# A change to a kernel

A Trainium2 kernel in raw Bass. Each change is traced through the code before it is run; then its result is given, and at the end why.

## The reference

~~~python
import math
import jax, jax.numpy as jnp
from jax import lax
import numpy as np
D_MODEL = 1024
BATCH = 1
SEQ = 1024
DEPTH = 2
N_MIXERS = 2
N_HEADS = 8
HEAD_DIM = 64
V_DIM = 2 * HEAD_DIM
Q_BLOCK = 128
ROPE_THETA = 10000.0
CONV_WIDTH = 3
D_FF = 2816
RMS_EPS = 1e-5
N_ATTN_LAYERS = (DEPTH + N_MIXERS - 1) // N_MIXERS
N_CONV_LAYERS = (DEPTH + N_MIXERS - 2) // N_MIXERS
kernel_name = 'hybrid_diffattn_shortconv_encoder'
def rms_norm(x, g):
    xf = x.astype(jnp.float32)
    y = xf * lax.rsqrt(jnp.mean(xf * xf, axis=-1, keepdims=True) + RMS_EPS)
    return (y * g.astype(jnp.float32)).astype(x.dtype)
def dwconv3(x, w):
    xp = jnp.pad(x, ((0, 0), (1, 1), (0, 0)))
    return xp[:, :-2] * w[0] + xp[:, 1:-1] * w[1] + xp[:, 2:] * w[2]
def rotary_cos_sin(positions, dim):
    inv_freq = ROPE_THETA ** (-jnp.arange(0, dim, 2, dtype=jnp.float32) / dim)
    ang = positions.astype(jnp.float32)[..., None] * inv_freq
    return jnp.cos(ang), jnp.sin(ang)
def apply_rotary(x, cos, sin):
    x1, x2 = jnp.split(x.astype(jnp.float32), 2, axis=-1)
    c = cos[:, :, None, :]
    s = sin[:, :, None, :]
    return jnp.concatenate([x1 * c - x2 * s, x2 * c + x1 * s], axis=-1).astype(x.dtype)
def diff_attention(h, positions, w_qkv, lq1, lk1, lq2, lk2, subln_g, w_o, lambda_init):
    B, S, _ = h.shape
    q, k, v = jnp.split(h @ w_qkv, 3, axis=-1)
    q = q.reshape(B, S, 2 * N_HEADS, HEAD_DIM)
    k = k.reshape(B, S, 2 * N_HEADS, HEAD_DIM)
    v = v.reshape(B, S, N_HEADS, V_DIM)
    cos, sin = rotary_cos_sin(positions, HEAD_DIM)
    q = apply_rotary(q, cos, sin) * (HEAD_DIM ** -0.5)
    k = apply_rotary(k, cos, sin)
    q = q.reshape(B, S, N_HEADS, 2, HEAD_DIM)
    k = k.reshape(B, S, N_HEADS, 2, HEAD_DIM)
    lq1f, lk1f = lq1.astype(jnp.float32), lk1.astype(jnp.float32)
    lq2f, lk2f = lq2.astype(jnp.float32), lk2.astype(jnp.float32)
    lam = jnp.exp(jnp.sum(lq1f * lk1f)) - jnp.exp(jnp.sum(lq2f * lk2f)) + lambda_init
    nb = S // Q_BLOCK
    qb = q.reshape(B, nb, Q_BLOCK, N_HEADS, 2, HEAD_DIM).transpose(1, 0, 2, 3, 4, 5)
    def attend(q_blk):
        s = jnp.einsum('bqhcd,bkhcd->bhcqk', q_blk, k, preferred_element_type=jnp.float32)
        p = jax.nn.softmax(s, axis=-1)
        a = p[:, :, 0] - lam * p[:, :, 1]
        return jnp.einsum('bhqk,bkhe->bqhe', a.astype(v.dtype), v)
    o = lax.map(attend, qb)
    o = o.transpose(1, 0, 2, 3, 4).reshape(B, S, N_HEADS, V_DIM)
    o = rms_norm(o, subln_g) * (1.0 - lambda_init)
    return o.reshape(B, S, N_HEADS * V_DIM) @ w_o
def short_conv_mixer(h, w_in, conv_w, w_out):
    b, c, u = jnp.split(h @ w_in, 3, axis=-1)
    return (b * dwconv3(c * u, conv_w)) @ w_out
def conv_ffn(h, w_up, conv_w, conv_b, w_down):
    u = dwconv3(h @ w_up, conv_w) + conv_b
    gate, val = jnp.split(u, 2, axis=-1)
    return (jax.nn.silu(gate) * val) @ w_down
def setup_inputs(seed: int = 0) -> dict:
    key = jax.random.key(seed)
    ks = jax.random.split(key, 24)
    def nrm(k, shape, scale):
        return jax.random.normal(k, shape, dtype=jnp.float32) * scale
    NA, NC, L = N_ATTN_LAYERS, N_CONV_LAYERS, DEPTH
    x = nrm(ks[0], (BATCH, SEQ, D_MODEL), 1.0)
    positions = jnp.broadcast_to(jnp.arange(SEQ, dtype=jnp.int32), (BATCH, SEQ))
    return {
        'x': x,
        'positions': positions,
        'attn_norm_g': 1.0 + nrm(ks[1], (NA, D_MODEL), 0.02),
        'attn_w_qkv': nrm(ks[2], (NA, D_MODEL, 3 * D_MODEL), D_MODEL ** -0.5),
        'attn_lambda_q1': nrm(ks[3], (NA, HEAD_DIM), 0.1),
        'attn_lambda_k1': nrm(ks[4], (NA, HEAD_DIM), 0.1),
        'attn_lambda_q2': nrm(ks[5], (NA, HEAD_DIM), 0.1),
        'attn_lambda_k2': nrm(ks[6], (NA, HEAD_DIM), 0.1),
        'attn_subln_g': 1.0 + nrm(ks[7], (NA, V_DIM), 0.02),
        'attn_w_o': nrm(ks[8], (NA, D_MODEL, D_MODEL), D_MODEL ** -0.5),
        'conv_norm_g': 1.0 + nrm(ks[9], (NC, D_MODEL), 0.02),
        'conv_w_in': nrm(ks[10], (NC, D_MODEL, 3 * D_MODEL), D_MODEL ** -0.5),
        'conv_w': nrm(ks[11], (NC, CONV_WIDTH, D_MODEL), CONV_WIDTH ** -0.5),
        'conv_w_out': nrm(ks[12], (NC, D_MODEL, D_MODEL), D_MODEL ** -0.5),
        'ffn_norm_g': 1.0 + nrm(ks[13], (L, D_MODEL), 0.02),
        'ffn_w_up': nrm(ks[14], (L, D_MODEL, 2 * D_FF), D_MODEL ** -0.5),
        'ffn_conv_w': nrm(ks[15], (L, CONV_WIDTH, 2 * D_FF), CONV_WIDTH ** -0.5),
        'ffn_conv_b': nrm(ks[16], (L, 2 * D_FF), 0.02),
        'ffn_w_down': nrm(ks[17], (L, D_FF, D_MODEL), D_FF ** -0.5),
        'final_norm_g': 1.0 + nrm(ks[18], (D_MODEL,), 0.02),
    }
def reference(x, positions, attn_norm_g, attn_w_qkv, attn_lambda_q1, attn_lambda_k1, attn_lambda_q2, attn_lambda_k2, attn_subln_g, attn_w_o, conv_norm_g, conv_w_in, conv_w, conv_w_out, ffn_norm_g, ffn_w_up, ffn_conv_w, ffn_conv_b, ffn_w_down, final_norm_g):
    for i in range(DEPTH):
        if i % N_MIXERS == 0:
            a = i // N_MIXERS
            lambda_init = 0.8 - 0.6 * math.exp(-0.3 * i)
            h = rms_norm(x, attn_norm_g[a])
            x = x + diff_attention(h, positions, attn_w_qkv[a], attn_lambda_q1[a], attn_lambda_k1[a],
                                   attn_lambda_q2[a], attn_lambda_k2[a], attn_subln_g[a], attn_w_o[a],
                                   lambda_init)
        else:
            c = i // N_MIXERS
            h = rms_norm(x, conv_norm_g[c])
            x = x + short_conv_mixer(h, conv_w_in[c], conv_w[c], conv_w_out[c])
        h = rms_norm(x, ffn_norm_g[i])
        x = x + conv_ffn(h, ffn_w_up[i], ffn_conv_w[i], ffn_conv_b[i], ffn_w_down[i])
    return rms_norm(x, final_norm_g)
_drawn_inputs = setup_inputs
def setup_inputs(seed=0):
    import zlib
    import numpy as np
    out = dict(_drawn_inputs(seed))
    spreads = {}
    factors = {'attn_lambda_q2': 35.789,
     'attn_subln_g': 2.86,
     'conv_norm_g': 2.721,
     'ffn_norm_g': 2.842,
     'ffn_conv_b': 2.929,
     'final_norm_g': 8.422}
    for name, (base, spread) in spreads.items():
        noise = np.random.default_rng([zlib.crc32(name.encode()), seed]).standard_normal(out[name].shape)
        drawn = base * np.exp(spread * noise) if base else spread * noise
        out[name] = __import__('jax').numpy.asarray(drawn.astype(out[name].dtype))
    for name, factor in factors.items():
        out[name] = (out[name] * factor).astype(out[name].dtype)
    return out
~~~

## The kernel

This version passes the check below. Parts that the changes do not touch are left out, as marked.

~~~python
from contextlib import ExitStack
import numpy as np
import concourse.bass as bass
from concourse import mybir
F32 = mybir.dt.float32
F32R = mybir.dt.float32r
I32 = mybir.dt.int32
ALU = mybir.AluOpType
ACT = mybir.ActivationFunctionType
AX_X = mybir.AxisListType.X
P = 128
D = 1024
S = 1024
KT = D // P
HALF = 512
# ... lines 16 to 18 left out
HEADS = 8
HD = 64
VD = 2 * HD
QT = S // P
EPS = 1e-5
# ... lines 24 to 36 left out
T_QKV = 0
T_WO = T_QKV + 3 * HEADS
# ... lines 39 to 43 left out
def wait(eng, sem, value):
    if isinstance(value, int) and value <= 0:
        return
    eng.wait_ge(sem, value)
def build(nc, x_in, positions, weights, params_in, consts_in, lams_in, out):
    ctx = ExitStack()
    with ctx:
        def sb(name, shape, dt=F32, stack=ctx):
            return stack.enter_context(nc.sbuf_tensor(name, shape, dt))
        def sem(name):
            return ctx.enter_context(nc.semaphore(name))
# ... lines 55 to 57 left out
        X = sb("X", [P, KT, S])
        XGh = sb("XGh", [P, KT, S], F32R)
        XGl = sb("XGl", [P, KT, S], F32R)
        Wraw = sb("Wraw", [P, 2, 1024])
        Wh = sb("Wh", [P, 2, 1024], F32R)
        Wl = sb("Wl", [P, 2, 1024], F32R)
        R = sb("R", [P, S])
        acc = sb("acc", [P, S])
        sq = sb("sq", [P, 2, S])
        cu = sb("cu", [P, S + 2])
        par = sb("par", [P, N_PARAM])
        con = sb("con", [P, N_CONST])
        ones = sb("ones", [P, P])
        lam = sb("lam", [P, 8])
# ... lines 72 to 78 stand in the diff
        with ExitStack() as two:
            Hh = sb("Hh", [P, 2, S], F32R, two)
            Hl = sb("Hl", [P, 2, S], F32R, two)
            rawg = sb("rawg", [P, S + 2], F32, two)
            rawv = sb("rawv", [P, S + 2], F32, two)
            Tg = sb("Tg", [P, S], F32, two)
            Tv = sb("Tv", [P, 2, S], F32, two)
# ... lines 86 to 95 left out
        V = [XGh[:, 6, :], XGh[:, 7, :]]
# ... lines 97 to 109 left out
        def slot(s):
            return PS[:, s * 1024:(s + 1) * 1024]
        def gcol(norm, kt):
            return par[:, C_NORM + norm * KT + kt:C_NORM + norm * KT + kt + 1]
        w_in = [sem("w_in0"), sem("w_in1")]
        w_hi, w_lo = sem("w_hi"), sem("w_lo")
        x_in_sem = [sem(f"x_in{k}") for k in range(KT)]
        x_again = [sem(f"x_again{k}") for k in range(2)]
        first_in = [sem("k_first"), sem("q_first"), sem("v_first")]
        small_in, ones_set, pos_in = sem("small_in"), sem("ones_set"), sem("pos_in")
# ... lines 120 to 126 stand in the diff
        vt_done, vt_out, q_out, k_out = sem("vt_done"), sem("vt_out"), sem("q_out"), sem("k_out")
        q_st, k_st, v_st = sem("q_stored"), sem("k_stored"), sem("v_stored")
        tab, sin_done = sem("rotary_tables"), sem("sin_done")
        lam_sum, lam_exp, lam_done = sem("lam_sum"), sem("lam_exp"), sem("lam_done")
        land_in = [sem(f"landed{r}") for r in range(5)]
        kh_made, kl_made, qh_made, ql_made = sem("kh_made"), sem("kl_made"), sem("qh_made"), sem("ql_made")
        vh_made, vl_made = sem("vh_made"), sem("vl_made")
        s_done, nb_done, e_done = sem("s_done"), sem("nb_done"), sem("e_done")
        inv_done, co_done, a_done, t_done = sem("inverse_done"), sem("coef_done"), sem("a_done"), sem("t_done")
        ah_made, al_made = sem("ah_made"), sem("al_made")
        s0sq_done, dg_done = sem("s0sq_done"), sem("dg_done")
        pv_half = sem("pv_half")
        pv_done, o_copied, o_sq, ss_done = sem("pv_done"), sem("o_copied"), sem("o_squared"), sem("ss_done")
        ln_done, z_done, o_scaled = sem("ln_done"), sem("z_done"), sem("o_scaled")
        yh_made, yl_made = sem("yh_made"), sem("yl_made")
        dense_done = [sem("dense0_done"), sem("dense1_done")]
        c_done, c_free, cu_made, ct_mid, ct_made = (sem("conv_mm_done"), sem("conv_mm_free"), sem("cu_made"),
                                                    sem("ct_mid"), sem("ct_made"))
        cy_made, cyh, cyl, c_pad = sem("cy_made"), sem("cyh_made"), sem("cyl_made"), sem("conv_pad")
        F = [{k: sem(f"f{l}_{k}") for k in ("done", "free", "mid", "tap", "conv", "silu", "h", "hh", "hl", "pad")}
             for l in range(2)]
        block = ctx.enter_context(nc.Block())
        def load_tile(eng, n, s):
            wait(eng, w_lo, n - 1)
            eng.dma_start(Wraw[:, s, :], weights[bass.ds(n, 1)].rearrange("a p n -> p (a n)")).then_inc(w_in[s], 16)
        def split_hi(act, n_half, s, done, jobs):
            wait(act, done, jobs)
            act.wait_ge(w_in[s], 16 * (n_half + 1))
            act.activation(Wh[:, s, :], Wraw[:, s, :], ACT.Copy).then_inc(w_hi, 1)
        def split_lo(pool, n, s):
            pool.wait_ge(w_hi, n + 1)
            pool.tensor_tensor(Wl[:, s, :], Wraw[:, s, :], Wh[:, s, :].bitcast(F32), ALU.subtract).then_inc(w_lo, 1)
        def products(pe, ps, wh, wl, mh, ml, first, last):
            for w, m, begin in ((wh, mh, first), (wh, ml, False), (wl, mh, False)):
                for h in range(2):
                    ins = pe.matmul(ps[:, h * HALF:(h + 1) * HALF], w, m[:, h * HALF:(h + 1) * HALF],
                                    start=begin, stop=last and w is wl)
            return ins
        def full_job(pe, n, s, ps_slot, mh, ml, done, ready=None):
            pe.wait_ge(w_lo, n + 1)
            for kt in range(KT):
                if ready is not None:
                    pe.wait_ge(ready[0], kt + 1)
                    pe.wait_ge(ready[1], kt + 1)
                c = slice(kt * P, (kt + 1) * P)
                ins = products(pe, slot(ps_slot), Wh[:, s, c], Wl[:, s, c], mh[:, kt, :], ml[:, kt, :],
# ... lines 173 to 179 stand in the diff
            ins.then_inc(N[n]["sum"], 1)
        def x_ready(eng, n, kt):
            if n == 0:
# ... lines 183 to 213 stand in the diff
            return par[:, k:k + 1] if is_first(g) else par[:, bass.ds(g * 16 + k, 1)]
        def conv_col(ft, c):
            return par[:, bass.ds(ft * 3 + (C_CONV + c), 1)]
        def lagged(q, first, tail):
            return (not first or q >= 0) and (not tail or q < QT)
        def on(q, first, tail):
            return q % 2 == 0 and lagged(q, first, tail)
        def run_steps(eng, step, last):
            for ii in range(QT):
                step(0, ii, first=True, parity=0)
            with eng.Fori(0, HEADS // 2 - 1) as pair:
# ... lines 225 to 241 left out
        def _(sp):
            sp.dma_start(X[:, 0, :], x_in[0]).then_inc(x_in_sem[0], 16)
            sp.dma_start(par[:, :], params_in).then_inc(small_in, 16)
            sp.dma_start(con[:, :], consts_in).then_inc(small_in, 16)
            load_tile(sp, 0, 0)
            sp.dma_start(lams, lams_in.partition_broadcast(P)).then_inc(small_in, 16)
            for kt in range(1, KT):
# ... lines 249 to 255 stand in the diff
            def load_part(dst, dram, h, c, landed):
                for half in range(2):
                    sp.dma_start(dst[half * HD:(half + 1) * HD, :],
                                 dram[bass.ds(h, 1), c * HD:(c + 1) * HD, :].rearrange("a p n -> p (a n)")
# ... lines 260 to 273 left out
            sp.wait_ge(N[0]["r"], 1)
# ... lines 275 to 309 left out
            sp.wait_ge(kl_made, 2 * HEADS)
            sp.wait_ge(ql_made, 4 * HEADS)
            sp.dma_start(X[:, 4:8, :], x_in[4:8].rearrange("k p n -> p k n")).then_inc(x_again[1], 16)
            sp.wait_ge(t_done, HEADS * QT)
            sp.dma_start(X[:, 0:4, :], x_in[0:4].rearrange("k p n -> p k n")).then_inc(x_again[0], 16)
# ... lines 315 to 317 left out
            for kt in range(KT):
                sp.wait_ge(final_out, kt + 1)
                sp.dma_start(out[kt], X[:, kt, :]).then_inc(stored, 16)
            sp.wait_ge(stored, 16 * KT)
        @block.tensor
        def _(pe):
            def v_transpose(h):
                pe.wait_ge(v_out, h + 1)
                wait(pe, vt_out, h)
                for t in range(KT):
                    ins = pe.transpose(slot(3)[:, t * P:(t + 1) * P], v_res[:, t * P:(t + 1) * P], ident)
                ins.then_inc(vt_done, 1)
            def qkv_pair(pair, first):
                for a in range(2):
                    h = pair * 2 + a
                    n = pair * 6 + a * 3
# ... lines 334 to 348 stand in the diff
            with pe.Fori(1, HEADS // 2) as pair:
                qkv_pair(pair, False)
            def scores(h, i, q, parity):
                for c in range(2):
# ... lines 353 to 356 left out
                    wait(pe, e_done, 2 * i + c - 1)
                    for half in range(2):
# ... lines 359 to 361 left out
                        ins = pe.matmul(slot(c)[:, cols], qs, Kl[parity][c][:, cols], start=False, stop=True)
                    ins.then_inc(s_done, 1)
            def transposes(i, q):
                pe.wait_ge(a_done, i + 1)
                wait(pe, al_made, i)
                for t in range(KT):
                    ins = pe.transpose(slot(2)[:, t * P:(t + 1) * P], P1[q % 4][:, t * P:(t + 1) * P], ident)
                ins.then_inc(t_done, 1)
            def values(h, u, quarter, part):
                b = quarter % 2
                if part == 0:
                    pe.wait_ge(al_made, 2 * u + 2)
                    wait(pe, o_sq, u)
                if quarter == 0:
                    pe.wait_ge(vl_made, 2 * h + part + 1)
                for t in range(4 * part, 4 * part + 4):
                    c = slice(t * P, (t + 1) * P)
                    for w, m in ((0, Ah[b]), (0, Al[b]), (1, Ah[b])):
                        first, last = t == 0 and w == 0 and m is Ah[b], t == KT - 1 and w == 1
                        ins = pe.matmul(slot(3)[:, 0:2 * P], V[w][:, c], m[:, t, :], start=first, stop=last)
                ins.then_inc((pv_half, pv_done)[part], 1)
            def subln_sum(u, quarter):
                pe.wait_ge(o_sq, u + 1)
                pe.wait_ge(dg_done, 2 * u + 2)
                wait(pe, ln_done, u)
                pe.matmul(slot(3)[:, HALF:HALF + 2 * P], ones[:, :], osq, start=True, stop=False)
                for t in range(2):
                    b = 2 * quarter + t
# ... lines 390 to 395 stand in the diff
                    scores(h, i, ii, parity)
                if lagged(ii - 2, first, tail):
                    transposes(i - 2, (ii - 2) % QT)
                if on(ii - 6, first, tail):
                    subln_sum(h * 4 + (ii - 6) // 2, (ii - 6) // 2 % 4)
                if on(ii - 4, first, tail):
# ... lines 402 to 407 stand in the diff
            run_steps(pe, step, 12)
            def dense(d, base):
                def pair_of(pair):
                    for a in range(2):
# ... lines 412 to 422 stand in the diff
                def up(g, j, first=False):
                    if not first:
                        pe.wait_ge(f["free"], up_job(g, j, first) - 3)
                    full_job(pe, up_tile(g, j, first) + base, j % 2, j, XGh, XGl, f["done"],
                             (N[norm]["hi"], N[norm]["lo"]) if first and j == 0 else None)
                def last_down_ahead():
                    pe.wait_ge(f["hh"], 2 * LAST + 1)
                    pe.wait_ge(f["hl"], 2 * LAST + 1)
                    pe.wait_ge(w_lo, base + down_tile(LAST, 0, True) + 1)
# ... lines 432 to 435 left out
                def down(g, final=False):
# ... lines 437 to 440 left out
                    for m in range(KT):
                        d, s = m // 4, (m // 4 + (0 if final else 1)) % 2
                        if m % 4 == 0:
                            pe.wait_ge(w_lo, base + down_tile(g, d, final) + 1)
                        ps = (m + (0 if final else 1)) % 4
                        if final and m >= 4:
                            pe.wait_ge(N[norm + 1]["x"], m - 3)
                        else:
                            pe.wait_ge(f["free"], down_job(g, m, final) - 3)
                        for k in ((1,) if final and m < 4 else (0, 1)):
                            c = slice((2 * (m % 4) + k) * P, (2 * (m % 4) + k + 1) * P)
                            ins = products(pe, slot(ps), Wh[:, s, c], Wl[:, s, c], Hh[:, k, :], Hl[:, k, :],
                                           k == 0, k == 1)
                        ins.then_inc(f["done"], 1)
                pe.wait_ge(N[norm]["x"], KT - 1)
                up(0, 0, True)
# ... lines 457 to 463 stand in the diff
                    down(g - 1)
                    for j in (1, 2, 3):
                        up(g, j)
                down(LAST, True)
            ffn(0, T_FFN0, 1)
            def conv_pair(pair, first):
                for a in range(2):
                    for j in range(3):
                        n = pair * 6 + a * 3 + j
                        wait(pe, c_free, n - 2)
# ... lines 474 to 477 left out
            pe.wait_ge(N[2]["x"], KT - 1)
# ... lines 479 to 485 left out
            square_sum(pe, 4)
        @block.scalar
        def _(act):
            def w_hi_static(n, done=None, jobs=0):
# ... lines 490 to 500 stand in the diff
                    for j in range(3):
# ... lines 502 to 514 stand in the diff
            for pair in range(HEADS // 2):
                qkv_pair(pair, pair == 0)
                if pair == 1:
                    for c in range(2):
                        act.wait_ge(first_in[0], 64)
                        act.activation(Kh[0][c], land_first[c], ACT.Copy).then_inc(kh_made, 1)
# ... lines 521 to 528 left out
            def k_hi(h, parity, c):
# ... lines 530 to 532 left out
                act.activation(Kh[parity][c], land[c], ACT.Copy).then_inc(kh_made, 1)
            def q_hi(h, c, part):
# ... lines 535 to 538 left out
                act.activation(Q_later[c][:, cols], land[2 + c][:, cols], ACT.Copy, scale=-SCALE).then_inc(qh_made, 1)
            def v_hi(h, part):
                cols = slice(part * HALF, (part + 1) * HALF)
                wait(act, (pv_half, pv_done)[part], 4 * h)
                act.wait_ge(*((first_in[2], 16) if is_first(h) else (land_in[4], 16 * h)))
                act.activation(V[0][:, cols], land[4][:, cols], ACT.Copy).then_inc(vh_made, 1)
            def step(h, ii, first=False, tail=False, parity=0):
# ... lines 546 to 553 left out
                if not tail:
                    act.wait_ge(nb_done, 2 * i + 1)
                    wait(act, a_done, i - 1)
                    act.activation(P0[ii % 2], slot(0), ACT.Exp, bias=nb[:, 2 * (ii % 2):2 * (ii % 2) + 1],
                                   scale=-1.0, accum_out=rsum[:, 0, ii:ii + 1]).then_inc(e_done, 1)
                    act.wait_ge(nb_done, 2 * i + 2)
                    wait(act, t_done, i - 3)
                    act.activation(P1[ii % 4], slot(1), ACT.Exp, bias=nb[:, 2 * (ii % 2) + 1:2 * (ii % 2) + 2],
                                   scale=-1.0, accum_out=rsum[:, 1, ii:ii + 1]).then_inc(e_done, 1)
# ... lines 563 to 568 left out
                if on(ii - 5, first, tail):
# ... lines 570 to 572 left out
                    act.activation(osb, slot(3)[:, 0:2 * P], ACT.Copy, scale=lam[:, 5:6]).then_inc(o_copied, 1)
                    wait(act, ss_done, u)
                    act.activation(osq, slot(3)[:, 0:2 * P], ACT.Square).then_inc(o_sq, 1)
                if on(ii - 8, first, tail):
                    u, uq = h * 4 + (ii - 8) // 2, (ii - 8) // 2
                    act.wait_ge(o_scaled, u + 1)
                    act.activation(Yh[:, bass.ds(h + uq // 4, 1), uq % 4 * 2 * P:(uq % 4 + 1) * 2 * P], ot3, ACT.Copy
                                   ).then_inc(yh_made, 1)
# ... lines 581 to 592 left out
            def dense(d, base, norm):
                for kt in range(KT):
                    w_hi_static(base + kt + 2, dense_done[d], kt + 1)
                    norm_act(act, norm, kt)
            dense(0, T_WO, 1)
            def ffn(l, base, norm):
                f = F[l]
                def split_next(t_half, s, jobs):
                    split_hi(act, base // 2 + t_half, s, f["done"], jobs)
                def up(g, j, first):
# ... lines 603 to 610 stand in the diff
                        wait(act, f["h"], 2 * g + ht)
                        dst = Tg[:, :]
                    else:
                        wait(act, f["hl"], 2 * g + ht - 1)
                        dst = Tv[:, ht, :]
                    act.activation(dst, raws[kind][:, 1:S + 1], ACT.Identity, bias=ffn_col(l, g, ht, kind, 3),
                                   scale=ffn_col(l, g, ht, kind, 1)).then_inc(f["mid"], 1)
# ... lines 618 to 620 left out
                    else:
                        act.wait_ge(f["h"], 2 * g + ht + 1)
                        act.activation(Hh[:, ht, :], Tv[:, ht, :], ACT.Copy).then_inc(f["hh"], 1)
# ... lines 624 to 631 left out
                for m in range(KT):
                    if m % 4 == 3 and norm < 3:
                        w_hi_static(base + down_tile(LAST, m // 4, True) + 2, f["done"], down_job(LAST, m, True) + 1)
                    norm_act(act, norm + 1, m)
            ffn(0, T_FFN0, 1)
            def conv_pair(pair, first):
                for a in range(2):
                    ft = pair * 2 + a
# ... lines 640 to 647 stand in the diff
                    act.wait_ge(cy_made, ft + 1)
                    act.activation(Yh[:, bass.ds(ft, 1), :], sq[:, 0:1, :], ACT.Copy).then_inc(cyh, 1)
            conv_pair(0, True)
            with act.Fori(1, KT // 2) as pair:
# ... lines 652 to 665 stand in the diff
            for c in range(2):
                pr = cu[:, 4 * HD + c * HD:4 * HD + (c + 1) * HD]
                dve.tensor_tensor(pr, lams[:, 2 * c * HD:(2 * c + 1) * HD], lams[:, (2 * c + 1) * HD:(2 * c + 2) * HD],
                                  ALU.mult).then_inc(lam_sum, 1)
                dve.wait_ge(lam_sum, 2 * c + 1)
                dve.reduce_sum(lam[:, c:c + 1], pr, axis=AX_X).then_inc(lam_sum, 1)
            dve.tensor_scalar(lam[:, 5:6], par[:, C_SUBG:C_SUBG + 1], 1.0 - LAMBDA_INIT, None, ALU.mult
                              ).then_inc(lam_done, 1)
            dve.wait_ge(pos_in, 16)
            ang, k_ = sin_r, cos_r
            tabled(1, dve.tensor_scalar(ang, rot_a.bitcast(I32), con[:, C_FREQ:C_FREQ + 1], None, ALU.mult))
            tabled(2, dve.tensor_scalar(k_, ang, 1.0 / (2.0 * np.pi), MAGIC, ALU.mult, ALU.add))
            tabled(3, dve.tensor_scalar(k_, k_, -MAGIC, None, ALU.add))
# ... lines 679 to 690 stand in the diff
                                     op0=ALU.add, op1=ALU.subtract).then_inc(lam_done, 1)
            tabled(11, dve.tensor_tensor(cos_r, cos_r, R[:, :], ALU.mult))
            tabled(12, dve.scalar_tensor_tensor(out=sin_r, in0=sin_r, scalar=con[:, C_SIGN:C_SIGN + 1], in1=R[:, :],
                                                op0=ALU.mult, op1=ALU.mult))
            def rotate(n_done, n_rot, ps_slot, res, out_sem, h, st_sem, before, count):
                dve.wait_ge(qkv_done, n_done)
                wait(dve, before, count)
                dve.tensor_tensor(rot_a, slot(ps_slot), cos_r, ALU.mult).then_inc(rot_sum, 1)
                for q in range(4):
                    o, i = slice(32 * q, 32 * q + 32), slice(32 * (q ^ 1), 32 * (q ^ 1) + 32)
                    ins = dve.tensor_tensor(rot_b[o], slot(ps_slot)[i], sin_r[o], ALU.mult)
                ins.then_inc(rot_read, 1)
                dve.wait_ge(rot_sum, n_rot)
                dve.wait_ge(rot_read, n_rot)
                wait(dve, st_sem, h * 16)
                dve.tensor_tensor(res, rot_a, rot_b, ALU.add).then_inc(out_sem, 1)
            def qkv_head(h):
                dve.wait_ge(qkv_done, 3 * h + 1)
                wait(dve, vt_done, h)
                dve.tensor_tensor(v_res, slot(0), R[:, :], ALU.mult).then_inc(v_out, 1)
                rotate(3 * h + 2, 2 * h + 1, 1, q_res, q_out, h, q_st, k_out, h)
                rotate(3 * h + 3, 2 * h + 2, 2, k_res, k_out, h, k_st, q_out, h + 1)
            def q_lo(h, c, part, src):
                up, cols = slice(HD, P), slice(part * HALF, (part + 1) * HALF)
                dve.wait_ge(qh_made, 4 * h + 2 * part + c + 1)
                dst = Q_of(h)[c][up, cols]
                dve.scalar_tensor_tensor(out=dst, in0=src[c][up, cols], scalar=-SCALE, in1=dst.bitcast(F32),
                                         op0=ALU.mult, op1=ALU.subtract).then_inc(ql_made, 1)
# ... lines 719 to 727 left out
            def minimum(i, ii, c):
                b = 2 * (ii % 2) + c
                dve.wait_ge(s_done, 2 * i + c + 1)
                dve.tensor_reduce(nb[:, b:b + 1], slot(c), axis=AX_X, op=ALU.min).then_inc(nb_done, 1)
            def step(h, ii, first=False, tail=False, parity=0):
# ... lines 733 to 735 left out
                if lagged(ii - 1, first, tail):
                    dve.wait_ge(e_done, 2 * i)
                    wait(dve, co_done, 2 * i - 2)
                    dve.reciprocal(coef[:, 0:1], rsum[:, 1, (ii - 1) % QT:(ii - 1) % QT + 1]).then_inc(inv_done, 1)
                if not tail:
                    minimum(i, ii, 1)
                if lagged(ii - 1, first, tail):
                    q = (ii - 1) % QT
                    dve.wait_ge(co_done, 2 * i)
                    dve.scalar_tensor_tensor(out=P1[q % 4], in0=P1[q % 4], scalar=coef[:, 3:4],
                                             in1=P0[q % 2], op0=ALU.mult, op1=ALU.add).then_inc(a_done, 1)
                if lagged(ii - 2, first, tail):
# ... lines 748 to 750 left out
                    dve.tensor_tensor(Al[q // 2 % 2][:, :, cols], slot(2).rearrange("p (t n) -> p t n", n=P),
# ... lines 752 to 755 left out
                    q_lo(h + 1, ii - 5, 0, land[2:4])
            run_steps(dve, step, 9)
            def add_and_norm(kt, ps_slot, done, jobs, norm):
                dve.wait_ge(done, jobs)
# ... lines 760 to 765 stand in the diff
                add_and_norm(kt, kt % 2, dense_done[0], kt + 1, 1)
            norm_lo(dve, 1, KT - 1)
            def ffn(l, norm):
                f = F[l]
                for t in (rawg, rawv):
                    dve.memset(t[:, 0:1], 0.0)
                    ins = dve.memset(t[:, S + 1:S + 2], 0.0)
                ins.then_inc(f["pad"], 1)
                dve.wait_ge(f["pad"], 1)
                norm_r(dve, norm)
                def up(g, j, first):
                    kind, ht = j % 2, j // 2
                    dve.wait_ge(f["done"], up_job(g, j, first) + 1)
                    raw = raws[kind]
                    dve.tensor_tensor(raw[:, 1:S + 1], slot(j), R[:, :], ALU.mult).then_inc(f["free"], 1)
                    T = Tg[:, :] if kind == 0 else Tv[:, ht, :]
                    dve.wait_ge(f["mid"], 4 * g + j + 1)
                    dve.scalar_tensor_tensor(out=T, in0=raw[:, 0:S], scalar=ffn_col(l, g, ht, kind, 0), in1=T,
                                             op0=ALU.mult, op1=ALU.add).then_inc(f["tap"], 1)
                    dve.wait_ge(f["tap"], 4 * g + j + 1)
                    dve.scalar_tensor_tensor(out=T, in0=raw[:, 2:S + 2], scalar=ffn_col(l, g, ht, kind, 2), in1=T,
                                             op0=ALU.mult, op1=ALU.add).then_inc(f["conv"], 1)
                    if kind == 1:
                        dve.wait_ge(f["conv"], 4 * g + j + 1)
                        dve.wait_ge(f["silu"], 2 * g + ht + 1)
                        dve.tensor_tensor(T, Tg[:, :], T, ALU.mult).then_inc(f["h"], 1)
# ... lines 792 to 796 left out
                with dve.Fori(1, GROUPS) as g:
                    up(g, 0, False)
                    for m in range(KT):
                        dve.wait_ge(f["done"], down_job(g - 1, m, False) + 1)
                        dve.tensor_tensor(X[:, m, :], slot((m + 1) % 4), X[:, m, :], ALU.add).then_inc(f["free"], 1)
                    for j in (1, 2, 3):
                        up(g, j, False)
                for m in range(KT):
                    add_and_norm(m, m % 4, f["done"], down_job(LAST, m, True) + 1, norm + 1)
                if norm < 3:
                    norm_lo(dve, norm + 1, KT - 1)
            ffn(0, 1)
            dve.memset(cu[:, 0:1], 0.0)
            dve.memset(cu[:, S + 1:S + 2], 0.0).then_inc(c_pad, 1)
            dve.wait_ge(c_pad, 1)
            norm_r(dve, 2)
            def conv_tile(ft):
                n = ft * 3
                c_t, u_t, T = acc[:, :], sq[:, 0, :], sq[:, 1, :]
                dve.wait_ge(c_done, n + 1)
                dve.tensor_tensor(c_t, slot(0), R[:, :], ALU.mult).then_inc(c_free, 1)
                dve.wait_ge(c_done, n + 2)
                wait(dve, cyl, ft)
                dve.tensor_tensor(u_t, slot(1), R[:, :], ALU.mult).then_inc(c_free, 1)
                dve.wait_ge(c_free, n + 2)
                dve.tensor_tensor(cu[:, 1:S + 1], c_t, u_t, ALU.mult).then_inc(cu_made, 1)
                dve.wait_ge(ct_mid, ft + 1)
                for e, (off, tap) in enumerate(((0, 0), (2, 2))):
                    dve.scalar_tensor_tensor(out=T, in0=cu[:, off:off + S], scalar=conv_col(ft, tap), in1=T,
                                             op0=ALU.mult, op1=ALU.add).then_inc(ct_made, 1)
                    dve.wait_ge(ct_made, 2 * ft + e + 1)
                dve.wait_ge(c_done, n + 3)
                dve.tensor_tensor(c_t, slot(2), R[:, :], ALU.mult).then_inc(c_free, 1)
                dve.wait_ge(c_free, n + 3)
                dve.tensor_tensor(u_t, T, c_t, ALU.mult).then_inc(cy_made, 1)
                dve.wait_ge(cyh, ft + 1)
                dve.tensor_tensor(Yl[:, bass.ds(ft, 1), :], sq[:, 0:1, :], Yh[:, bass.ds(ft, 1), :].bitcast(F32),
                                  ALU.subtract).then_inc(cyl, 1)
            conv_tile(0)
            with dve.Fori(1, KT) as ft:
                conv_tile(ft)
            for kt in range(KT):
# ... lines 839 to 854 stand in the diff
                pool.tensor_tensor(Kl[parity][c], src[c], Kh[parity][c].bitcast(F32), ALU.subtract).then_inc(kl_made, 1)
            def v_lo(h, part):
                cols = slice(part * HALF, (part + 1) * HALF)
# ... lines 858 to 860 left out
            for begin, end in ((1, 7), (7, T_WO // 2 + 1)):
# ... lines 862 to 868 left out
            def step(h, ii, first=False, tail=False, parity=0):
                i = h * QT + ii
                if lagged(ii - 1, first, tail):
                    q = (ii - 1) % QT
                    pool.wait_ge(inv_done, i)
                    pool.tensor_tensor(coef[:, 1:2], coef[:, 0:1], lam[:, 4:5], ALU.mult).then_inc(co_done, 1)
                    pool.wait_ge(co_done, 2 * i - 1)
                    wait(pool, a_done, i - 1)
                    pool.tensor_tensor(coef[:, 3:4], coef[:, 1:2], rsum[:, 0, q:q + 1], ALU.mult).then_inc(co_done, 1)
                    wait(pool, dg_done, i - 1)
# ... lines 879 to 881 left out
                    wait(pool, ss_done, h * 4 + (ii - 9) // 2 + 2)
                    pool.tensor_tensor(dg[:, q * P:(q + 1) * P], con[:, C_EPSI:C_EPSI + P],
                                       coef[:, 2:3].to_broadcast([P, P]), ALU.mult).then_inc(dg_done, 1)
                if on(ii - 9, first, tail):
                    u, uq = h * 4 + (ii - 9) // 2, (ii - 9) // 2
                    dst = bass.ds(h + uq // 4, 1), slice(uq % 4 * 2 * P, (uq % 4 + 1) * 2 * P)
                    pool.wait_ge(yh_made, u + 1)
                    pool.tensor_tensor(Yl[:, dst[0], dst[1]], ot3, Yh[:, dst[0], dst[1]].bitcast(F32), ALU.subtract
                                       ).then_inc(yl_made, 1)
                if on(ii - 7, first, tail):
                    u = h * 4 + (ii - 7) // 2
                    pool.wait_ge(z_done, u + 1)
                    wait(pool, yl_made, u)
                    pool.tensor_tensor(ot, osb, z, ALU.mult).then_inc(o_scaled, 1)
                if tail:
# ... lines 897 to 899 left out
                if ii in (5, 6) and not is_last(h):
                    k_lo(h + 1, 1 - parity, ii - 5, land)
            run_steps(pool, step, 15)
# ... lines 903 to 909 stand in the diff
                        split_lo(pool, pair * 2 + a, a)
                for m in range(KT):
# ... lines 912 to 918 stand in the diff
                for a in range(2):
                    split_lo(pool, pair * 2 + a, a)
            dense(T_COUT, 3)
            ffn(T_FFN1, 3)
def _up_tiles(w):
    n = w.shape[1] // P
    return w.reshape(KT, P, n, P).transpose(2, 1, 0, 3).reshape(n, P, D)
def _down_tiles(w):
    return w.reshape(GROUPS, 2, P, 2, 4, P).transpose(0, 3, 2, 4, 1, 5).reshape(GROUPS, 2, P, D)
# ... lines 928 to 934 left out
def kernel(x, positions, attn_norm_g, attn_w_qkv, attn_lambda_q1, attn_lambda_k1, attn_lambda_q2, attn_lambda_k2,
# ... lines 936 to 959 left out
    ins = {
# ... lines 961 to 972 left out
~~~

## The check

Each version is built for the chip and then run in the instruction-level simulator with its race detector on. The run must end, and the outputs must be finite and agree with the reference within bounds. A version can fail by a data race, a semaphore race, a deadlock, NaN or inf, wrong values, a read of memory that it has not written, or a refusal by the build. The simulator fills memory that was never written with NaN and refuses most reads of bytes that still belong to an earlier tile. The race detector takes semaphore waits and drains, with what follows from them, as order. Queue order serves between TensorE's matmuls and transposes, except in the row-tile case below; on another engine it does not order a compute instruction's write after an earlier compute instruction's read, whatever the distance. It also counts as data races, when nothing orders them, two engines on one PSUM bank and 32-partition quadrant, reads included; two matmuls from different row tiles of one tiling mode into one bank and quadrant; and two Pool instructions in which different Q7 cores both read or both write the same 16 partitions, the cores being counted from each operand's start partition. A wait on an engine's compute instruction covers its earlier compute instructions. Most reads of SBUF or PSUM bytes last written under another tensor's name are refused, padding included.

## Change 1, to the kernel above

~~~diff
--- before.py
+++ after.py
@@ -72,7 +72,6 @@
         nb = sb("nb", [P, 4])
         rsum = sb("rsum", [P, 2, QT])
         coef = sb("coef", [P, 4])
-        epsb = sb("epsb", [P, 1])
         with ExitStack() as one:
             Yh = sb("Yh", [P, KT, S], F32R, one)
             Yl = sb("Yl", [P, KT, S], F32R, one)
@@ -120,7 +119,7 @@
         lam_ch = sem("lam_ch")
         stored = sem("stored")
         N = [dict(x=sem(f"n{n}_x_final"), hi=sem(f"n{n}_hi"), lo=sem(f"n{n}_lo"), sq=sem(f"n{n}_sq"),
-                  used=sem(f"n{n}_sq_used"), sum=sem(f"n{n}_sum"), root=sem(f"n{n}_root"), r=sem(f"n{n}_r"))
+                  used=sem(f"n{n}_sq_used"), sum=sem(f"n{n}_sum"), read=sem(f"n{n}_sum_read"), r=sem(f"n{n}_r"))
              for n in range(5)]
         final_out = sem("final_out")
         qkv_done, v_out, rot_read, rot_sum = sem("qkv_done"), sem("v_out"), sem("rot_read"), sem("rot_sum")
@@ -173,7 +172,7 @@
                                kt == 0, kt == KT - 1)
             ins.then_inc(done, 1)
         def square_sum(pe, n):
-            pe.wait_ge(N[n]["used"], KT)
+            pe.wait_ge(N[n]["used"], KT - 1)
             for h in range(2):
                 ins = pe.matmul(slot(3)[:, h * HALF:(h + 1) * HALF], ones[:, :], acc[:, h * HALF:(h + 1) * HALF],
                                 start=True, stop=True)
@@ -183,31 +182,32 @@
                 eng.wait_ge(x_in_sem[kt], 16)
             else:
                 eng.wait_ge(N[n]["x"], kt + 1)
+        def norm_hi(act, n, kt):
+            x_ready(act, n, kt)
+            act.activation(XGh[:, kt, :], X[:, kt, :], ACT.Copy, scale=gcol(n, kt)).then_inc(N[n]["hi"], 1)
+        def norm_square(act, n, kt):
+            x_ready(act, n, kt)
+            wait(act, N[n]["used"], kt - 2)
+            dst = acc[:, :] if kt == 0 else sq[:, kt % 2, :]
+            act.activation(dst, X[:, kt, :], ACT.Square).then_inc(N[n]["sq"], 1)
         def norm_act(act, n, kt):
-            x_ready(act, n, kt)
             if n < 4:
-                act.activation(XGh[:, kt, :], X[:, kt, :], ACT.Copy, scale=gcol(n, kt)).then_inc(N[n]["hi"], 1)
-            wait(act, N[n]["used"], kt - 1)
-            act.activation(sq[:, kt % 2, :], X[:, kt, :], ACT.Square).then_inc(N[n]["sq"], 1)
+                norm_hi(act, n, kt)
+            norm_square(act, n, kt)
         def norm_lo(dve, n, kt):
             dve.wait_ge(N[n]["hi"], kt + 1)
             dve.scalar_tensor_tensor(out=XGl[:, kt, :], in0=X[:, kt, :], scalar=gcol(n, kt),
                                      in1=XGh[:, kt, :].bitcast(F32), op0=ALU.mult, op1=ALU.subtract
                                      ).then_inc(N[n]["lo"], 1)
-        def norm_sum(pool, n, kt):
-            pool.wait_ge(N[n]["sq"], kt + 1)
-            if kt == 0:
-                ins = pool.tensor_copy(acc[:, :], sq[:, 0, :])
-            else:
-                pool.wait_ge(N[n]["used"], kt)
-                ins = pool.tensor_tensor(acc[:, :], acc[:, :], sq[:, kt % 2, :], ALU.add)
-            ins.then_inc(N[n]["used"], 1)
-        def norm_root(act, n):
-            act.wait_ge(N[n]["sum"], 1)
-            act.activation(sq[:, 0, :], slot(3), ACT.Sqrt, bias=epsb[:, 0:1], scale=1.0 / D).then_inc(N[n]["root"], 1)
+        def norm_sum(eng, n, kt):
+            eng.wait_ge(N[n]["sq"], kt + 1)
+            wait(eng, N[n]["used"], kt - 1)
+            eng.tensor_tensor(acc[:, :], acc[:, :], sq[:, kt % 2, :], ALU.add).then_inc(N[n]["used"], 1)
         def norm_r(dve, n):
-            dve.wait_ge(N[n]["root"], 1)
-            dve.reciprocal(R[:, :], sq[:, 0, :]).then_inc(N[n]["r"], 1)
+            dve.wait_ge(N[n]["sum"], 1)
+            dve.tensor_scalar(R[:, :], slot(3), 1.0 / D, None, ALU.mult).then_inc(N[n]["read"], 1)
+            dve.wait_ge(N[n]["read"], 1)
+            dve.tensor_scalar(R[:, :], R[:, :], EPS, -0.5, ALU.add, ALU.mult).then_inc(N[n]["r"], 1)
             dve.wait_ge(N[n]["r"], 1)
         def ffn_col(l, g, ht, kind, c):
             k = C_FFN + ((l * FT + ht) * 2 + kind) * 4 + c
@@ -249,7 +249,7 @@
                 sp.dma_start(X[:, kt, :], x_in[kt]).then_inc(x_in_sem[kt], 16)
             load_tile(sp, 1, 1)
             sp.wait_ge(N[0]["lo"], KT)
-            sp.wait_ge(N[0]["used"], KT)
+            sp.wait_ge(N[0]["sq"], KT)
             sp.dma_start(rot_a.bitcast(I32), positions.partition_broadcast(P)).then_inc(pos_in, 16)
             def whole(dram, h):
                 return dram[bass.ds(h, 1)].rearrange("a p n -> p (a n)")
@@ -334,15 +334,15 @@
                     wait(pe, v_out, h)
                     full_job(pe, n, a, 0, XGh, XGl, qkv_done,
                              (N[0]["hi"], N[0]["lo"]) if first and a == 0 else None)
-                    if first and a == 0:
-                        square_sum(pe, 0)
                     wait(pe, rot_read, 2 * h - 1)
                     full_job(pe, n + 1, (a + 1) % 2, 1, XGh, XGl, qkv_done)
                     if first and a == 0:
-                        pe.wait_ge(N[0]["root"], 1)
-                    v_transpose(h)
+                        square_sum(pe, 0)
                     wait(pe, rot_read, 2 * h)
                     full_job(pe, n + 2, a, 2, XGh, XGl, qkv_done)
+                    if first and a == 0:
+                        pe.wait_ge(N[0]["read"], 1)
+                    v_transpose(h)
             pe.wait_ge(ones_set, 1)
             pe.wait_ge(small_in, 48)
             qkv_pair(0, True)
@@ -390,6 +390,17 @@
                     ins = pe.matmul(slot(3)[:, HALF + t * P:HALF + (t + 1) * P], ones[:, :],
                                     dg[:, b * P:(b + 1) * P], start=False, stop=t == 1)
                 ins.then_inc(ss_done, 1)
+            def dense_ahead(a, kts):
+                pe.wait_ge(w_lo, T_WO + a + 1)
+                pe.wait_ge(e_done, 2 * HEADS * QT)
+                for kt in kts:
+                    pe.wait_ge(yh_made, 4 * kt + 4)
+                    pe.wait_ge(yl_made, 4 * kt + 4)
+                    c = slice(kt * P, (kt + 1) * P)
+                    ins = products(pe, slot(a), Wh[:, a, c], Wl[:, a, c], Yh[:, kt, :], Yl[:, kt, :],
+                                   kt == 0, kt == KT - 1)
+                if kt == KT - 1:
+                    ins.then_inc(dense_done[0], 1)
             def step(h, ii, first=False, tail=False, parity=0):
                 i = h * QT + ii
                 if not tail:
@@ -402,6 +413,8 @@
                     values(h, h * 4 + (ii - 4) // 2, (ii - 4) // 2 % 4, 0)
                 if on(ii - 5, first, tail):
                     values(h, h * 4 + (ii - 5) // 2, (ii - 5) // 2 % 4, 1)
+                if tail:
+                    dense_ahead(*((0, (0, 1)), (0, (2, 3)), (0, (4, 5, 6)), (1, (0, 1, 2)), (1, (3, 4, 5, 6)))[ii - QT])
             pe.wait_ge(v_out, HEADS)
             pe.wait_ge(rot_read, 2 * HEADS)
             pe.wait_ge(vt_out, HEADS)
@@ -412,11 +425,13 @@
                         n = pair * 2 + a
                         wait(pe, N[1 + 2 * d]["x"], n - 1)
                         full_job(pe, n + base, a, a, Yh, Yl, dense_done[d])
-                pair_of(0)
+                if d == 0:
+                    for a in range(2):
+                        dense_ahead(a, (KT - 1,))
+                else:
+                    pair_of(0)
                 with pe.Fori(1, KT // 2) as pair:
                     pair_of(pair)
-            pe.wait_ge(yh_made, 4 * HEADS)
-            pe.wait_ge(yl_made, 4 * HEADS)
             dense(0, T_WO)
             def ffn(l, base, norm):
                 f = F[l]
@@ -457,7 +472,7 @@
                 square_sum(pe, norm)
                 for j in (1, 2):
                     up(0, j, True)
-                pe.wait_ge(N[norm]["root"], 1)
+                pe.wait_ge(N[norm]["read"], 1)
                 up(0, 3, True)
                 with pe.Fori(1, GROUPS) as g:
                     up(g, 0)
@@ -490,11 +505,13 @@
                 split_hi(act, n // 2, n % 2, done, jobs)
             act.wait_ge(small_in, 48)
             act.wait_ge(ones_set, 1)
-            norm_act(act, 0, 0)
+            norm_hi(act, 0, 0)
             w_hi_static(0)
             for kt in range(1, KT):
-                norm_act(act, 0, kt)
+                norm_hi(act, 0, kt)
             w_hi_static(1)
+            for kt in range(KT):
+                norm_square(act, 0, kt)
             def qkv_pair(pair, first):
                 for a in range(2):
                     h = pair * 2 + a
@@ -502,13 +519,12 @@
                         c = 3 * a + j
                         split_hi(act, pair * 3 + (c + 2) // 2, c % 2, qkv_done, pair * 6 + c + 1)
                         if first and c == 0:
-                            norm_root(act, 0)
                             act.wait_ge(tab, 10)
                             act.activation(sin_r, sin_r, ACT.Sin).then_inc(sin_done, 1)
                             act.activation(cos_r, cos_r, ACT.Sin).then_inc(sin_done, 1)
                             act.wait_ge(lam_sum, 4)
                             act.activation(lam[:, 2:4], lam[:, 0:2], ACT.Exp).then_inc(lam_exp, 1)
-                        if j == 1:
+                        if j == 2:
                             act.wait_ge(vt_done, h + 1)
                             wait(act, v_st, h * 16)
                             act.activation(vt_res, slot(3), ACT.Copy).then_inc(vt_out, 1)
@@ -603,8 +619,6 @@
                     t_off = j if first else (0, 3, 4, 5)[j]
                     t_half = (t_off + 2) // 2 if first else 2 + (g - 1) * 3 + (t_off + 2) // 2
                     split_next(t_half, t_off % 2, up_job(g, j, first) + 1)
-                    if first and j == 0:
-                        norm_root(act, norm)
                     kind, ht = j % 2, j // 2
                     act.wait_ge(f["free"], up_job(g, j, first) + 1)
                     if kind == 0:
@@ -640,8 +654,6 @@
                     for j in range(3):
                         c = 3 * a + j
                         split_hi(act, T_CIN // 2 + pair * 3 + (c + 2) // 2, c % 2, c_done, pair * 6 + c + 1)
-                        if first and c == 0:
-                            norm_root(act, 2)
                         if j == 1:
                             act.wait_ge(cu_made, ft + 1)
                             act.activation(sq[:, 1, :], cu[:, 1:S + 1], ACT.Copy, scale=conv_col(ft, 1)).then_inc(ct_mid, 1)
@@ -652,14 +664,14 @@
                 conv_pair(pair, False)
             dense(1, T_COUT, 3)
             ffn(1, T_FFN1, 3)
-            norm_root(act, 4)
         @block.vector
         def _(dve):
-            dve.memset(epsb[:, :], EPS)
             dve.memset(ones[:, :], 1.0).then_inc(ones_set, 1)
             dve.wait_ge(small_in, 48)
             for kt in range(KT):
                 norm_lo(dve, 0, kt)
+            for kt in range(1, KT):
+                norm_sum(dve, 0, kt)
             def tabled(count, ins):
                 ins.then_inc(tab, 1)
                 dve.wait_ge(tab, count)
@@ -679,12 +691,12 @@
             for t in range(3):
                 tabled(4 + t, dve.scalar_tensor_tensor(out=ang, in0=k_, scalar=-TWO_PI[t], in1=ang,
                                                        op0=ALU.mult, op1=ALU.add))
+            norm_r(dve, 0)
             tabled(7, dve.tensor_scalar(k_, ang, float(np.pi / 2), -2.0 * np.pi, ALU.is_gt, ALU.mult))
             tabled(8, dve.scalar_tensor_tensor(out=k_, in0=ang, scalar=float(np.pi / 2), in1=k_,
                                                op0=ALU.add, op1=ALU.add))
             tabled(9, dve.tensor_scalar(k_, k_, PI_IN, -PI_IN, ALU.min, ALU.max))
             tabled(10, dve.tensor_scalar(ang, ang, PI_IN, -PI_IN, ALU.min, ALU.max))
-            norm_r(dve, 0)
             dve.wait_ge(sin_done, 2)
             dve.wait_ge(lam_exp, 1)
             dve.scalar_tensor_tensor(out=lam[:, 4:5], in0=lam[:, 3:4], scalar=-LAMBDA_INIT, in1=lam[:, 2:3],
@@ -760,6 +772,8 @@
                 dve.tensor_tensor(X[:, kt, :], slot(ps_slot), X[:, kt, :], ALU.add).then_inc(N[norm]["x"], 1)
                 if norm < 4 and kt:
                     norm_lo(dve, norm, kt - 1)
+                elif norm == 4 and kt > 1:
+                    norm_sum(dve, norm, kt - 1)
             dve.wait_ge(x_again[0], 16)
             dve.wait_ge(x_again[1], 16)
             for kt in range(KT):
@@ -839,16 +853,14 @@
                 add_and_norm(kt, kt % 2, dense_done[1], kt + 1, 3)
             norm_lo(dve, 3, KT - 1)
             ffn(1, 3)
+            norm_sum(dve, 4, KT - 1)
             norm_r(dve, 4)
             for kt in range(KT):
                 dve.scalar_tensor_tensor(out=X[:, kt, :], in0=X[:, kt, :], scalar=gcol(4, kt), in1=R[:, :],
                                          op0=ALU.mult, op1=ALU.mult).then_inc(final_out, 1)
         @block.gpsimd
         def _(pool):
-            norm_sum(pool, 0, 0)
             split_lo(pool, 0, 0)
-            for kt in range(1, KT):
-                norm_sum(pool, 0, kt)
             split_lo(pool, 1, 1)
             def k_lo(h, parity, c, src):
                 pool.wait_ge(kh_made, 2 * h + c + 1)
@@ -903,7 +915,8 @@
             def dense(base, norm):
                 for kt in range(KT):
                     split_lo(pool, base + kt + 2, kt % 2)
-                    norm_sum(pool, norm, kt)
+                    if kt:
+                        norm_sum(pool, norm, kt)
             def ffn(base, norm):
                 with pool.Fori((base + 2) // 2, (base + 2 * FT + 2 * GROUPS) // 2) as pair:
                     for a in range(2):
@@ -912,7 +925,8 @@
                     if m % 4 == 3 and norm < 3:
                         n = base + down_tile(LAST, m // 4, True) + 2
                         split_lo(pool, n, n % 2)
-                    norm_sum(pool, norm + 1, m)
+                    if m and norm < 3:
+                        norm_sum(pool, norm + 1, m)
             dense(T_WO, 1)
             ffn(T_FFN0, 1)
             with pool.Fori((T_CIN + 2) // 2, (T_COUT + 2) // 2) as pair:
~~~

### Trace

1. The diff, hunk by hunk.
- `epsb` (4 bytes per partition) is removed, with its memset.
- Semaphore key `root` becomes `read`.
- `square_sum` waits `used >= KT - 1` instead of `KT`.
- `norm_act` is split into `norm_hi` and `norm_square`; square 0 goes straight into `acc`, and later ones use `sq[:, kt % 2, :]`.
- `norm_sum` starts from kt 1 and takes any engine.
- `norm_root` (ScalarE Sqrt into `sq`) is removed. `norm_r` reads slot 3 into `R` by `1.0 / D`, then applies `EPS, -0.5, ALU.add, ALU.mult`.
- SP waits `N[0]["sq"]` instead of `used` before loading `rot_a`.
- `qkv_pair` on PE: `square_sum` follows job n+1 and `v_transpose` follows job n+2. ACT copies slot 3 at `j == 2`.
- `dense_ahead` on slots 0 and 1 is added in the tail steps and opens `dense(0)`.
- ffn waits `read`. The ACT order for norm 0 changes, and sums for norms 0 and 4 move to VectorE.
- Pool skips kt 0 and norm 4.

2. Do the squares and sums hand over buffers correctly? Square 0 writes `acc`, square 1 `sq[1]`, square 2 `sq[0]`. Square 3 rewrites `sq[1]` after `wait(act, N[n]["used"], 1)`, which sum 1 raises. Sum 1 waits `sq >= 2`, so `acc` has been written. Sum 4 waits `sq >= 5` and `used >= 3`; sum 7 waits `sq >= 8` and `used >= 6`, and brings `used` to 7 = KT - 1. That matches `pe.wait_ge(N[n]["used"], KT - 1)`.

3. Does norm 4 work on VectorE? `elif norm == 4 and kt > 1: norm_sum(dve, norm, kt - 1)` runs sums 1 to 6, and sum 7 stands after `ffn(1, 3)`. Sum 1, after add 2, needs `sq >= 2`, so `x >= 2`; three adds are already issued. Pool has `if m and norm < 3`, so no sum is doubled. `square_sum(pe, 4)` overwrites slot 3 after `used` 7, which follows VectorE's add of m = 7 out of slot 3.

4. Can startup deadlock? PE job 0 needs hi and lo. ACT issues all eight `norm_hi` with tile 0 after the first, then tile 1, then the squares. VectorE does eight `norm_lo`, then the sums. PE job 1 needs `w_lo >= 2`, which Pool gives. `square_sum` then has `used` 7. VectorE stops in `norm_r(dve, 0)` between table steps 6 and 7 until `sum`, which depends on none of tables 7 to 10. ACT waits `tab` 10 only after its split for c = 0, so tile 2 is available to PE. Nothing closes a cycle.

5. Does `v_transpose` overwrite the sum in slot 3? The first one waits `N[0]["read"]`, raised by the PSUM-reading instruction. Later ones wait `vt_out >= h`. ACT's copy at `j == 2` follows its c = 2 split, whose wait is on job n+2; PE issues the transpose next, needing `v_out`, which VectorE makes from job n. This is also acyclic.

6. Does the position DMA race with the sums? It waits `lo >= 8` and `sq >= 8`, so every read of `X` is over, but sums reading `sq` and `acc` may not be. Where `rot_a` lies is in left-out lines, so that stays open; reading X's old bytes would be covered.

7. Is `dense_ahead` ordered? The tail runs ii = 8 to 12, five entries, and the tuple has five. At ii = 8 slot 0 starts with kt 0, 1; `e_done >= 128` means ACT's last exponential has read slots 0 and 1, and those waited on `nb_done`, so the minima are finished too. `w_lo >= 25` or 26 is reached by Pool's `(7, T_WO // 2 + 1)` pairs, whose body is mostly left out. For kt = 6, `yh_made >= 28` and `yl_made >= 28` need only head 6. Slot 0 takes 0..6 and slot 1 takes 0..6; `dense_ahead(a, (KT - 1,))` then adds kt 7 with stop and raises `dense_done[0]`. `start` is true only at kt 0, and slots 2 and 3 are other banks, so the open groups are not cleared.

8. Are the new operands legal? `tensor_scalar` on fp32 from one PSUM input into SBUF is permitted: the Trainium skill's PSUM page allows VectorE to read any dtype there. The in-place second instruction waits `read`, so its read follows the write. Full in-place overlap is same-address, and `r` is waited before use.

9. What does `R` hold? The old path gave `1 / sqrt(sum / D + EPS)`. The new path is `R = sum / D`, then `(R + EPS) * -0.5`. The second operation is `ALU.mult`, not a power. With mean square 1, R is about -0.5 where the reference wants 1; no printed consumer corrects it. So the values are certainly wrong. Does the error stay finite?

10. Follow the sizes. Norm 0: R about -0.5, scores small. The sub-norm restores the attention output's magnitude: 2.86 × 0.8 ≈ 2.3, through `w_o` about 2.3. X has mean square about 6.2, rms 2.5.
Norm 1: R ≈ -3.1, h ≈ 2.5 × 3.1 × 2.84 ≈ 22. The gated product is about 22² / 1.4 ≈ 340, so X ≈ 340 and mean square ≈ 1.2e5.
Norm 2: R ≈ -6e4, h ≈ 340 × 6e4 × 2.72 ≈ 5e7. The conv mixer multiplies three such factors, about 1e23, and adds that to X.
Norm 3: `Square` of 1e23 is 1e46, past fp32's 3.4e38, so `acc` is inf and so is the sum.

11. Then R is -inf, `raw` is ±inf, and the taps add infinities of opposite sign: NaN enters T, Hh, the down product and X. The final `scalar_tensor_tensor` leaves it in `X`, which SP stores to `out`. The margin is about four orders over the 1.8e19 where a square overflows, so rough estimates suffice. Even a smaller X would leave R × XG beyond fp32 in norm 3.

12. Weighing: the printed handovers of semaphores and banks close, apart from `rot_a`'s hidden place. The multiplication in `norm_r` is certain on every schedule. It first makes wrong finite values, and through cubic growth ends in inf and NaN in the output. The forecast is a non-finite result, with plain wrong values the nearest alternative.

Verdict before the run: it produces NaN or inf (chance of passing: 2 in 100).

### Result

The version produced NaN or inf.

~~~text
NonfiniteError: dt.float32@X_set:[[8192, 128], [1, 1024]]_acted has 129738 nonfinite elements, 98.98223876953125%
~~~

## Trying a fix

Step 9 found it: `norm_r` multiplies by -0.5 with `ALU.mult` where a power is needed. The message names `X`, row 8192 = `KT * S`, with `_acted`, and counts 129738 of 128 × 1024 elements nonfinite, which fits the overflow of `Square` in step 10. The exponent -0.5 calls for `ALU.pow`.

~~~diff
--- before.py
+++ after.py
@@ -208,5 +208,5 @@
             dve.tensor_scalar(R[:, :], slot(3), 1.0 / D, None, ALU.mult).then_inc(N[n]["read"], 1)
             dve.wait_ge(N[n]["read"], 1)
-            dve.tensor_scalar(R[:, :], R[:, :], EPS, -0.5, ALU.add, ALU.mult).then_inc(N[n]["r"], 1)
+            dve.tensor_scalar(R[:, :], R[:, :], EPS, -0.5, ALU.add, ALU.pow).then_inc(N[n]["r"], 1)
             dve.wait_ge(N[n]["r"], 1)
         def ffn_col(l, g, ht, kind, c):
~~~

With `ALU.pow`, `R` becomes `(sum / D + EPS)` to the power -0.5, the factor that the reference's `rms_norm` uses, in all five norms that share `norm_r`. Waits, operands and space stay the same. The name `ALU.pow` appears nowhere in the printed code, and a race past the early stop could have been hidden by it. The printed handovers close, so a pass is likely. Chance of passing: 92 in 100.

The patched version was refused by the build.

~~~text
DOES NOT COMPILE: (TensorScalarPtr: I-6530)Source Kernel "kernel:"File "kernel.py",line 210 [INTERNAL_ERROR] [NCC_IXCG864] ISA check failed
 6# 0x00005557BACFF59B in bin/walrus_driver
[cut]
~~~

### A second try, on top of the first

The first try's diagnosis stands, but its patch fell short: the build refuses it. The cut message names `kernel.py` line 210, which, counted from the hunk heads, is the patched `ALU.pow` instruction in `norm_r`; its ISA check failed, so that power is not to be had there on VectorE. The run reached no simulation. A repair has to supply a square root by accepted instructions. The kernel before the change passed with ScalarE's `ACT.Sqrt` and VectorE's `reciprocal`. VectorE can still evacuate slot 3 and raise `read`, now with `EPS` added by the same instruction; ScalarE takes the root of `R` in place, and VectorE inverts it. This needs neither `epsb` nor `sq`. ScalarE's calls return to their former places, and its own `sq` count, `KT + 1`, signals the root.

~~~diff
--- before.py
+++ after.py
@@ -204,9 +204,12 @@
             wait(eng, N[n]["used"], kt - 1)
             eng.tensor_tensor(acc[:, :], acc[:, :], sq[:, kt % 2, :], ALU.add).then_inc(N[n]["used"], 1)
+        def norm_root(act, n):
+            act.wait_ge(N[n]["read"], 1)
+            act.activation(R[:, :], R[:, :], ACT.Sqrt).then_inc(N[n]["sq"], 1)
         def norm_r(dve, n):
             dve.wait_ge(N[n]["sum"], 1)
-            dve.tensor_scalar(R[:, :], slot(3), 1.0 / D, None, ALU.mult).then_inc(N[n]["read"], 1)
-            dve.wait_ge(N[n]["read"], 1)
-            dve.tensor_scalar(R[:, :], R[:, :], EPS, -0.5, ALU.add, ALU.pow).then_inc(N[n]["r"], 1)
+            dve.tensor_scalar(R[:, :], slot(3), 1.0 / D, EPS, ALU.mult, ALU.add).then_inc(N[n]["read"], 1)
+            dve.wait_ge(N[n]["sq"], KT + 1)
+            dve.reciprocal(R[:, :], R[:, :]).then_inc(N[n]["r"], 1)
             dve.wait_ge(N[n]["r"], 1)
         def ffn_col(l, g, ht, kind, c):
@@ -520,4 +523,5 @@
                         split_hi(act, pair * 3 + (c + 2) // 2, c % 2, qkv_done, pair * 6 + c + 1)
                         if first and c == 0:
+                            norm_root(act, 0)
                             act.wait_ge(tab, 10)
                             act.activation(sin_r, sin_r, ACT.Sin).then_inc(sin_done, 1)
@@ -620,4 +624,6 @@
                     t_half = (t_off + 2) // 2 if first else 2 + (g - 1) * 3 + (t_off + 2) // 2
                     split_next(t_half, t_off % 2, up_job(g, j, first) + 1)
+                    if first and j == 0:
+                        norm_root(act, norm)
                     kind, ht = j % 2, j // 2
                     act.wait_ge(f["free"], up_job(g, j, first) + 1)
@@ -655,4 +661,6 @@
                         c = 3 * a + j
                         split_hi(act, T_CIN // 2 + pair * 3 + (c + 2) // 2, c % 2, c_done, pair * 6 + c + 1)
+                        if first and c == 0:
+                            norm_root(act, 2)
                         if j == 1:
                             act.wait_ge(cu_made, ft + 1)
@@ -665,4 +673,5 @@
             dense(1, T_COUT, 3)
             ffn(1, T_FFN1, 3)
+            norm_root(act, 4)
         @block.vector
         def _(dve):
~~~

`R` passes from VectorE to ScalarE by `read` and back by the ninth count of `sq`, which follows the eight squares through `used`, `sum` and `read`. The five calls stand where the passing kernel had them. At norm 0 ScalarE waits only for jobs 0 and 1 and the sums, so nothing closes a cycle. No buffer or semaphore is added. A fault in left-out lines remains possible. Chance of passing: 90 in 100.

The patched version passed the check.

The run confirms that a true inverse root in `R` suffices for the check; the patched version was not run on a chip. It cures the fault but gives up part of the change: ScalarE's root and its wait are back. "ScalarE waits only for jobs 0 and 1 and the sums" is false: `read` also stands behind `dve.wait_ge(pos_in, 16)` and table steps 1 to 6. No run tested the five calls singly.

## Why change 1 failed

The reference's `rms_norm` multiplies by the inverse square root of mean square + `EPS`, so the deciding rule is in the reference and the code. Before the change `ACT.Sqrt` followed by `dve.reciprocal` kept each factor correct. Without a root, each norm's factor grows with the square of x and its output with the cube. A chip would compute the same wrong factor.

The trace in hindsight. Step 9 decided it, by reading `-0.5` with `ALU.mult` as a product and not a power; steps 10 and 11 carried it to overflow. The recounted figures hold: -3.1, 22, about 346 for the gated product, about 5.6e7, about 1.8e23. The growth in step 10 is an estimate, and the message does not confirm the path through `acc`. Step 6 leaves `rot_a`'s place open and step 7 a mostly unprinted Pool body. The patched version passed with the same SP wait on `N[0]["sq"]` and the same `dense_ahead`, which settles both doubts for the check, though not for a chip.

To carry over. When a norm's inverse square root moves to another engine, evaluate the new two-operation instruction on one number and compare it with the reference: a -0.5 meant as an exponent is right only under a power operation, or as a factor between a logarithm and an exponential, and the engine must accept that operation. If the factor is wrong, follow its growth through the later norms to see whether the result stays finite.
